# A change to a kernel

A Trainium2 kernel in raw Bass. Each change is traced through the code before it is run; then its result is given, and at the end why.

## The inputs

From the reference program:

~~~python
D_MODEL = 1024
BATCH = 1
SEQ = 256
DEPTH = 2
N_MEM = 256
N_EVEN = (DEPTH + 1) // 2
N_ODD = DEPTH // 2
EPS = 1e-6
ROPE_THETA = 10000.0
GLA_HEADS = 4
GLA_DK = D_MODEL // 16
GLA_DV = D_MODEL // 8
GLA_GATE_RANK = 16
GLA_TAU = 16.0
GLA_CHUNK = 64
SB_HEADS = 8
SB_DH = D_MODEL // 16
SB_Q_BLOCK = 128
MOBA_HEADS = 8
MOBA_DH = D_MODEL // 16
MOBA_BLOCK = 256
MOBA_TOPK = 3
MOBA_Q_BLOCK = 64
RG_WIDTH = D_MODEL // 2
RG_BLOCKS = 8
RG_BDIM = RG_WIDTH // RG_BLOCKS
RG_CONV = 4
RG_C = 8.0
XA_HEADS = 4
XA_DH = D_MODEL // 8
PEER_HEADS = 8
PEER_NKEYS = 128
PEER_N = PEER_NKEYS * PEER_NKEYS
PEER_DQ = D_MODEL // 4
PEER_TOPK = 16
PEER_T_BLOCK = 128
EVEN_WIDTHS = (GLA_HEADS * GLA_DK, GLA_HEADS * GLA_DK, GLA_HEADS * GLA_DV, GLA_HEADS * GLA_DV,
               GLA_GATE_RANK, SB_HEADS * SB_DH, SB_HEADS * SB_DH, SB_HEADS * SB_DH)
EVEN_IN = sum(EVEN_WIDTHS)
EVEN_OUT = GLA_HEADS * GLA_DV + SB_HEADS * SB_DH
ODD_IN = sum(ODD_WIDTHS)
~~~

The reference program's inputs, by name, type and shape:

~~~text
x: float32 [1, 256, 1024]
mem: float32 [1, 256, 1024]
positions: int32 [1, 256]
ev_norm: float32 [1, 1024]
ev_w_in: float32 [1, 1024, 3088]
ev_gla_gate_up: float32 [1, 16, 256]
ev_gla_gate_b: float32 [1, 256]
ev_gla_out_norm: float32 [1, 128]
ev_w_out: float32 [1, 1024, 1024]
od_norm: float32 [1, 1024]
od_w_in: float32 [1, 1024, 2560]
od_q_norm: float32 [1, 64]
od_k_norm: float32 [1, 64]
od_conv_w: float32 [1, 4, 512]
od_conv_b: float32 [1, 512]
od_gate_a_w: float32 [1, 8, 64, 64]
od_gate_a_b: float32 [1, 512]
od_gate_x_w: float32 [1, 8, 64, 64]
od_gate_x_b: float32 [1, 512]
od_lambda: float32 [1, 512]
od_w_out: float32 [1, 1024, 1024]
xa_norm: float32 [2, 1024]
xa_mem_norm: float32 [2, 1024]
xa_wq: float32 [2, 1024, 512]
xa_wkv: float32 [2, 1024, 1024]
xa_q_norm: float32 [2, 128]
xa_k_norm: float32 [2, 128]
xa_wo: float32 [2, 512, 1024]
ffn_norm: float32 [2, 1024]
peer_wq: float32 [2, 1024, 2048]
peer_subkeys: float32 [2, 8, 2, 128, 128]
peer_u: float32 [2, 16384, 1024]
peer_v: float32 [2, 16384, 1024]
~~~

## The kernel

This version passes the check below. Parts that the changes do not touch are left out, as marked.

~~~python
import math
from contextlib import ExitStack
import concourse.bass as bass
import numpy as np
from concourse import mybir
D = 1024
T = 256
M = 256
P = 128
KC = D // P
TT = T // P
LAYERS = 2
# ... lines 13 to 24 left out
PAIRS = PE_H * PE_K
EV = dict(gq=0, gk=256, gv=512, gr=1024, gg=1536, sq=1552, sk=2064, sv=2576)
# ... lines 27 to 32 stand in the diff
                  ("gate_b", 2), ("gla_out_norm", 1), ("mo_q_norm", 1), ("mo_k_norm", 1),
# ... lines 34 to 39 left out
CONSTS = {}
# ... lines 41 to 45 left out
SLOTS = 8
UNITS = PAIRS * TT
# ... lines 48 to 51 left out
FIRST_FROM = (-108, -4)
# ... lines 53 to 65 stand in the diff
    return len(EARLY_HEADS) + 1 + (l * UNITS + u - PAIRS) // PAIRS
def lists_ready(l, u):
    if l == 0 and u < PAIRS:
        return groups_routed(l, u)
    return len(EARLY_HEADS) + 1 + (l * UNITS + u - PAIRS) // 32
def level_pairs(t):
    r = list(level_range(t))
    return [r[i:i + 2] for i in range(0, len(r), 2)]
# ... lines 74 to 79 left out
def constants():
    c = np.zeros((P, NCONST), np.float32)
    def put(name, a):
        at, n = CONSTS[name]
# ... lines 84 to 89 left out
    for m in range(P):
        half = m % 64 // 32
# ... lines 92 to 103 left out
def weight_blocks(d):
# ... lines 105 to 119 left out
    for t in range(TT):
# ... lines 121 to 125 left out
def ring_places(blocks):
# ... lines 127 to 151 stand in the diff
    jobs = [(44, f"out{e}.0"), (48, f"out{e}.1"), (53, f"mean_xa{e}"), (56, f"xq{e}"), (61, f"xqn{e}"),
            (64, f"xs{e}.0"), (64, f"xs{e}.1"), (68, f"xt{e}.0"), (68, f"xt{e}.1"), (70, f"xm{e}"),
            (72, f"xo{e}.0"), (74, f"xo{e}.1"), (77, f"mean_ffn{e}"), (80, f"pq{e}.0")]
    if l == t == 0:
        jobs += [(82, f"pq{e}.h"), (83, f"ps{e}.0")]
    jobs += [(84, f"pq{e}.1"), (85, f"ps{e}.{'0' if l or t else 'h'}"), (85, f"xr{e}.0"), (88, f"pq{e}.2"), (89, f"ps{e}.1"),
             (89, f"xr{e}.1"), (92, f"pq{e}.3"), (93, f"ps{e}.2"), (97, f"ps{e}.3")]
    return jobs
# ... lines 160 to 187 left out
def trunk(nc, d, out_d):
# ... lines 189 to 192 left out
    BLOCKS = weight_blocks(d)
    AT = {name: b for b, (name, _, _) in enumerate(BLOCKS)}
    PLACE = ring_places(BLOCKS)
    with ExitStack() as ctx:
        def sb(name, shape, dt=F):
            return ctx.enter_context(nc.sbuf_tensor(name, shape, dt))
        def sem(name):
            return ctx.enter_context(nc.semaphore(name))
        xT = sb("xT", [P, KC, T])
        hT = sb("hT", [P, KC, T])
# ... lines 203 to 205 left out
        ring = sb("ring", [P, RING, BLOCK])
        arena = sb("arena", [P, 16384])
# ... lines 208 to 228 left out
        def const(name):
            at, n = CONSTS[name]
            return cst[:, at:at + n]
        def vec(name):
            at, n = VECS[name]
# ... lines 234 to 247 left out
        slot = [arena[:, j * 2 * D:(j + 1) * 2 * D] for j in range(SLOTS)]
        yrow = late[:, D:2 * D]
        dots = red[:, PAIRS:2 * PAIRS]
# ... lines 251 to 256 stand in the diff
        hh = heads_of(h_flat[:, 0:1024])
        mixh = heads_of(late[:, 0:1024])
        sqh, sqf = heads_of(sqb[:, 0:1024]), heads_of(h_flat[:, 1024:2048])
        FIRST = [(arena[:, 0:BLOCK], arena[:, BLOCK:2 * BLOCK]), (ring[:, 2, :], spare)]
        sqT = [heads_of(f[:, 1536:2048]) for f, _ in FIRST]
        skT = [heads_of(xrow[:, 1, 0:512]), heads_of(FIRST[1][0][:, 2048:2560])]
        sv = [xrow[:, 1, 512:1024], FIRST[1][0][:, 2560:3072]]
        gqk = [heads_of(f[:, 0:512]) for f, _ in FIRST]
        gv = [yrow[:, 0:512], FIRST[1][0][:, 512:1024]]
# ... lines 266 to 270 left out
        go, gsq, groot = [f[:, 2048:2560] for f, _ in FIRST], [f[:, 2560:3072] for f, _ in FIRST], [s[:, 0:512] for _, s in FIRST]
# ... lines 272 to 299 left out
        diag = level_flat.rearrange('p (n m) -> p n m', m=P)[:, 0:DIAGS, :]
# ... lines 301 to 307 stand in the diff
        masks_in = sem("masks_in")
# ... lines 309 to 328 left out
        half_sq, half_root, half_ready = ([sem(f"half_{what}_{at}") for at in ("mix", "xa", "ffn")]
# ... lines 330 to 341 left out
        gathered = [sem(f"gathered{j}") for j in range(SLOTS)]
# ... lines 343 to 347 left out
        stored = sem("stored")
        block = ctx.enter_context(nc.Block())
        def full(eng, name):
            b, n = JOB[name]
            eng.wait_ge(psum_full[b], n + 1)
            return psum[:, b, :]
        def bank_free(name):
            return psum_free[JOB[name][0]]
        def copied(eng, *names):
            for name in names:
                b, n = JOB[name]
                eng.wait_ge(psum_free[b], n + 1)
        def half(ap, t):
            return ap[:, :, t * P:(t + 1) * P]
# ... lines 362 to 365 left out
        KIND = {"ev": 0, "od": 0, "xa": 1, "ffn": 2}
# ... lines 367 to 374 left out
        def slot_of(u):
            return (u + 1) % SLOTS
        def landed(eng, l, u):
            eng.wait_ge(gathered[slot_of(u)], 16 * (l * UNITS // SLOTS + u // SLOTS + 1))
        def taken(eng, l, u):
            for r in range(2):
                eng.wait_ge(expert_mm[r], l * UNITS + u + 1)
        @block.sync
        def _(sp):
            at, _ = CONSTS["levels"]
            sp.dma_start(half(xT, 0), d["xT"][0]).then_inc(in_x, 16)
            sp.dma_start(cst[:, 0:2 * P], d["consts"][:, 0:2 * P]).then_inc(in_small, 16)
            sp.dma_start(vecs[:], d["vecs"]).then_inc(in_small, 16)
            def load(b):
                name, src, _ = BLOCKS[b]
                s, _, before = PLACE[b]
                if before is not None:
# ... lines 392 to 398 stand in the diff
            sp.dma_start(gate_up[:], d["gate_up"]).then_inc(in_gate, 16)
            load(1)
            sp.dma_start(cst[:, 2 * P:at], d["consts"][:, 2 * P:at]).then_inc(in_rest, 16)
            load(2)
            load(3)
            sp.dma_start(cst[:, at:NCONST], d["consts"][:, at:NCONST]).then_inc(in_mem, 16)
            sp.dma_start(memT[:], d["memT"]).then_inc(in_mem, 16)
            sp.dma_start(half(xT, 1), d["xT"][1]).then_inc(in_mem, 16)
            sp.dma_start(w_rg[:], d["rg_gates"]).then_inc(in_mem, 16)
            sp.dma_start(sinT[:].bitcast(I32), d["positions"].to_broadcast([P, T])).then_inc(in_mem, 16)
            for b in range(RING, len(BLOCKS)):
                load(b)
                if BLOCKS[b][0] == "out010":
                    full(sp, f"zr.1.{sb_rounds(1) - 1}")
                    sp.dma_start(masks[1], d["consts"][:, at:NCONST]).then_inc(masks_in, 16)
                for l in range(LAYERS):
                    for t in range(TT):
                        if BLOCKS[b][0] == f"pq{l}{t}0":
# ... lines 417 to 425 stand in the diff
            clock = [FIRST_FROM[0]]
            def until(g):
                while clock[0] <= g:
                    yield
# ... lines 430 to 435 left out
                return psum[:, b, :], psum_full[b]
# ... lines 437 to 448 stand in the diff
                                  const("swap") if b else ident)
                    last.then_inc(done, 1)
            def experts(l, t, fronts, previous=None):
# ... lines 452 to 457 stand in the diff
                        for r in range(2):
                            rows_in = slice(64 * r, 64 * r + 64)
                            col = 64 * (r ^ b)
                            last = mm(acc[b][0][col:col + 64], diag[rows_in, u % DIAGS, rows_in],
                                      v[rows_in, b * BANK:(b + 1) * BANK], k == 0, k == PAIRS - 1)
                            if b == 1:
# ... lines 464 to 472 stand in the diff
                    pe.sem_inc(done, 1)
            def column_means(name, l, t):
                kind = KIND[name]
                o, done = job(f"mean_{name}{l}{t}" if kind else f"mean_{name}.{t}")
                for c in range(KC):
                    if c % 4 == 0:
                        pe.wait_ge(half_sq[kind], 2 * (2 * l + t) + c // 4 + 1)
                    last = mm(o[:, 0:P], ones, (sqf if name == "ev" else sqh)[:, c, :], c == 0, c == KC - 1)
                last.then_inc(done, 1)
            def features4(name, block_name, width, col, src, nk, beats, norm=None, between=None):
                for j in range(4):
                    yield from until(beats[j])
                    if j == 0:
                        o, done = job(name)
                        w = weights(block_name, width)
                    for k in range(nk):
                        if norm and j == 0:
                            pe.wait_ge(half_ready[norm[0]], KC * norm[1] + k + 1)
                        last = mm(o[:, j * P:(j + 1) * P], w[:, k, col + j * P:col + (j + 1) * P], src[:, k, :],
                                  k == 0, k == nk - 1)
                    if j == 3:
                        last.then_inc(done, 1)
                    if between and j in between:
                        yield from between[j]()
            def rows4(name, block_name, first):
                for k in range(KC):
                    if k % 2 == 0:
                        yield from until(first + k // 2)
                    if k == 0:
                        o, done = job(name)
                        w = weights(block_name)
# ... lines 504 to 531 stand in the diff
                    return slice(c, c + P)
                def rows_of(h):
                    return slice(64 * (h % 2), 64 * (h % 2) + 64)
# ... lines 535 to 541 stand in the diff
                        for i, h in mine:
# ... lines 543 to 549 stand in the diff
                        rem = soft[p % 2]
# ... lines 551 to 558 left out
                    if p:
                        pe.wait_ge(sb_wt, sb_count(t, p - 1))
                        if p == 1:
                            copied(pe, f"sv.{t}")
                        o, done = job(f"so.{t}.{p - 1}")
                        for i, h in enumerate(sb_heads(t, p - 1)):
                            for kt in range(tiles):
                                last = mm(o[rows_of(h), i * P:(i + 1) * P], sv[kt][:, h * 64:(h + 1) * 64],
# ... lines 567 to 574 stand in the diff
                    last = mm(o[:, a * P:(a + 1) * P], gate_up[:, a * P:(a + 1) * P], ggT[t][0:GLA_RANK, :])
# ... lines 576 to 580 left out
                for j, levels in enumerate(level_pairs(t)):
# ... lines 582 to 598 left out
                for h in range(4):
                    a, par = h // 2, h % 2
# ... lines 601 to 609 left out
            def memory0():
# ... lines 611 to 614 left out
                mm(o[:, 0:T], ones, red[:]).then_inc(done, 1)
# ... lines 616 to 626 left out
                for i in range(2):
                    yield from until(g + 36)
# ... lines 629 to 635 stand in the diff
                            w = weights("xv0")
# ... lines 637 to 639 left out
            def memory1():
                at = MEMORY_FROM
# ... lines 642 to 668 left out
            def later(t):
                g = LATER_FROM[t]
                def beats(first):
                    return [g + first + j for j in range(4)]
# ... lines 673 to 743 left out
            def tail(l, t):
                g, q = tail_from(l, t), 2 * l + t
                e = f"{l}{t}"
                def beats(first, step=1):
                    return [g + first + j // (2 if step == 0 else 1) for j in range(4)]
# ... lines 749 to 759 left out
                yield from features4(f"xq{e}", f"xq{e}", 512, 0, hh, KC, beats(56), (KIND["xa"], q))
# ... lines 761 to 764 left out
                yield from until(g + 64)
# ... lines 766 to 772 stand in the diff
                        last = mm(o[:, i * M:(i + 1) * M], xqh[:, 2 * j + i, :], knT[:, 2 * j + i, :])
# ... lines 774 to 776 left out
                for j in range(2):
# ... lines 778 to 781 left out
                            last = nc.tensor.transpose(o[:, c:c + P], xph[:, 2 * j + i, m * P:(m + 1) * P], ident)
# ... lines 783 to 788 stand in the diff
                        last = mm(o[:, h * P:(h + 1) * P], vM[:, m, h * P:(h + 1) * P], xpth[:, h, m, :], m == 0, m == 1)
# ... lines 790 to 792 left out
                for b in range(2):
                    yield from features4(f"xo{e}.{b}", f"xo{e}", 1024, 512 * b, oh, XA_H, beats(72 + 2 * b, 0))
# ... lines 795 to 810 left out
                def first_heads():
                    w = weights(f"pq{e}0")
                    for i, part in enumerate(("0", "h")):
                        o, done = job(f"pq{e}.{part}")
                        for j in range(2):
                            for k in range(KC):
                                if i == j == 0:
                                    pe.wait_ge(half_ready[KIND["ffn"]], KC * q + k + 1)
# ... lines 819 to 859 left out
        def _(act):
            count = [0]
            clock = [FIRST_FROM[0]]
            def until(g):
                while clock[0] <= g:
                    yield
# ... lines 866 to 875 left out
            def copy_out(name, dst, scale=1.0):
# ... lines 877 to 882 left out
                fn(dst, o, ACT.Copy, scale=scale).then_inc(bank_free(name), 1)
            def squares(name, l, t, i):
                dst = (sqf if name == "ev" else sqh)[:, 4 * i:4 * i + 4, :]
                fn(dst, half(xT, t)[:, 4 * i:4 * i + 4, :], ACT.Square).then_inc(half_sq[KIND[name]], 1)
            def root(name, job_name):
                o = full(act, job_name)
                fn(rstdh[:], o[:, 0:P], ACT.Ln, scale=1.0 / D, bias=EPS).then_inc(bank_free(job_name), 1)
                copied(act, job_name)
                fn(rstdh[:], rstdh[:], ACT.Exp, scale=-0.5).then_inc(half_root[KIND[name]], 1)
# ... lines 892 to 902 left out
            def exponentials(first, n, of):
                act.wait_ge(top_ready, of + 1)
                fn(top[:, first:first + n, :], top[:, first:first + n, :], ACT.Exp).then_inc(top_exp, 1)
            def rows_out(l, t, before):
                if before:
                    full(act, f"back{before[0]}.{before[1]}.1")
                for b in range(2):
                    o = full(act, f"acc{l}.{t}.{b}")
                    fn(yrow[:, b * BANK:(b + 1) * BANK], o, ACT.Copy).then_inc(bank_free(f"acc{l}.{t}.{b}"), 1)
            def gates_ready(l, u):
                act.wait_ge(routed, groups_routed(l, u))
            def experts(l, t, fronts, closed):
# ... lines 915 to 925 stand in the diff
                    gates_ready(l, u)
                    fn(gains[:, r:r + 1], gelus[:, r:r + 1], ACT.Copy, scale=gateT[:, u:u + 1]).then_inc(gain_done, 1)
                    act.wait_ge(gain_done, l * UNITS + u + 1)
# ... lines 929 to 933 left out
                    clock[0] = l * UNITS + u + 1
# ... lines 935 to 941 stand in the diff
                    act.wait_ge(in_x, 16)
                squares("ev", 0, t, 0)
# ... lines 944 to 967 stand in the diff
                    if p:
                        full(act, f"so.{t}.{p - 1}")
                    fn(stick[:, 0:width], o[:, 0:width], ACT.Exp).then_inc(bank_free(f"zr.{t}.{p}"), 1)
                def soften(p):
                    o = full(act, f"zs.{t}.{p}")
                    a = soft[p % 2][:, 0:width]
                    if p >= 2:
                        full(act, f"zr.{t}.{p - 2}")
# ... lines 976 to 978 left out
                def mixed(p):
                    h = sb_heads(t, p)
                    r, n = slice(64 * (h[0] % 2), 64 * (h[0] % 2) + 64), len(h)
                    o = full(act, f"so.{t}.{p}")
# ... lines 983 to 989 stand in the diff
                        weigh(p - 1)
# ... lines 991 to 1000 stand in the diff
# ... lines 1001 to 1003 left out
                for i, m in enumerate(LEVELS):
# ... lines 1005 to 1013 left out
# ... lines 1014 to 1020 stand in the diff
                o = full(act, f"go.{t}")
                link(fn(go[t], o, ACT.Copy))
                fn(gsq[t], o, ACT.Square).then_inc(bank_free(f"go.{t}"), 1)
# ... lines 1024 to 1026 left out
                o = full(act, f"gn.{t}")
                fn(groot[t], o, ACT.Ln, scale=1.0 / GLA_DV, bias=EPS).then_inc(bank_free(f"gn.{t}"), 1)
                copied(act, f"gn.{t}")
                fn(groot[t], groot[t], ACT.Exp, scale=-0.5).then_inc(gla_root, 1)
            def memory0():
# ... lines 1032 to 1035 left out
                for q in range(4):
                    fn(sqb[:, 2 * q * T:(2 * q + 2) * T], flat(memT[:, 2 * q:2 * q + 2, :]), ACT.Square).then_inc(squared, 1)
# ... lines 1038 to 1043 left out
                fn(rstd[:], o[:, 0:T], ACT.Ln, scale=1.0 / D, bias=EPS).then_inc(bank_free("norm_mem"), 1)
# ... lines 1045 to 1056 left out
                act.wait_ge(tables, 1)
# ... lines 1058 to 1064 stand in the diff
                for i in range(2):
                    yield from until(at + 4 * i + 4)
                    copy_out(f"xk1.{i}", knT[:, 2 * i:2 * i + 2, :])
                    key_squares(1, i)
                yield from until(at + 10)
# ... lines 1070 to 1074 left out
            def later(t):
# ... lines 1076 to 1086 left out
                for i, name in enumerate(("mq", "mk")):
                    yield from until(g + 19 + 4 * i)
                    if i == 1:
                        act.wait_ge(lam_b, 1)
                        for j, gate in enumerate(("ga", "gx")):
# ... lines 1092 to 1095 left out
                            ins.then_inc(bank_free(f"{gate}.{t}"), 1)
# ... lines 1097 to 1139 left out
            def tail(l, t):
# ... lines 1141 to 1182 left out
                for n in range(4):
# ... lines 1184 to 1186 left out
                    else:
                        for i, part in enumerate(("0", "h")):
# ... lines 1189 to 1199 stand in the diff
            def laters():
                for t in range(TT):
                    yield from later(t)
            first = [mixer(0), breaking(0), gla(0), memory0(), tail(0, 0)]
            ahead = [mixer(1), breaking(1), gla(1), tail(0, 1), memory1(), laters()]
            for c in range(FIRST_FROM[0], 0):
                clock[0] = c + 1
# ... lines 1207 to 1215 left out
        def _(dve):
            V = nc.vector
            count = [0]
            clock = [FIRST_FROM[0]]
            def until(g):
                while clock[0] <= g:
                    yield
# ... lines 1223 to 1230 left out
            def normed(name, l, t):
                dve.wait_ge(half_root[KIND[name]], 2 * l + t + 1)
                gain = vec(f"{name}_norm" if KIND[name] == 0 else f"{name}_norm{l}")
                for c in range(KC):
                    V.scalar_tensor_tensor(hh[:, c, :], half(xT, t)[:, c, :], gain[:, c:c + 1], rstdh[:], ALU.mult, ALU.mult)\
                        .then_inc(half_ready[KIND[name]], 1)
# ... lines 1237 to 1247 left out
            def best_keys(l, t, first, n):
# ... lines 1249 to 1257 left out
                def src(h):
# ... lines 1259 to 1344 left out
            def softmax(t, first, n, of):
                dve.wait_ge(top_exp, of + 1)
                e, d_ = top[:, first:first + n, :], small[:, 48 + first:48 + first + n]
                link(V.tensor_reduce(d_, e, X, ALU.add))
                link(V.reciprocal(d_, d_))
                V.tensor_tensor(gateT[:, t * PAIRS + PE_K * first:t * PAIRS + PE_K * (first + n)]
                                .rearrange("p (h k) -> p h k", k=PE_K), e,
                                d_.rearrange("p (h o) -> p h o", o=1).to_broadcast([P, n, PE_K]), ALU.mult)\
                    .then_inc(routed, 1)
# ... lines 1354 to 1376 left out
            def route_early(first, heads, n):
                if n == 0:
                    best_keys(0, 0, 2 * first, 2 * heads)
                elif n == 1:
                    candidates(0, first, heads)
                    best_pairs(first, heads)
                elif n == 2:
                    ranks(first, heads)
                else:
                    chosen(0, 0, first, heads)
# ... lines 1387 to 1399 stand in the diff
                    for f in fronts:
                        next(f, None)
            def mixer(t):
                g = FIRST_FROM[t]
                yield from until(g + 6)
# ... lines 1405 to 1413 stand in the diff
                    .to_broadcast([P, heads, width])
                def by_head(x):
                    return x[:, 0:heads * width].rearrange("p (h n) -> p h n", n=width)
                def remain(p):
                    o = full(dve, f"zs.{t}.{p}")
                    dve.wait_ge(sb_soft, sb_count(t, p))
                    a = by_head(soft[p % 2])
                    V.scalar_tensor_tensor(a, by_head(o), 0.0, a, ALU.max, ALU.add).then_inc(bank_free(f"zs.{t}.{p}"), 1)
                    copied(dve, f"zs.{t}.{p}")
                    V.scalar_tensor_tensor(a, a, -1.0, past, ALU.mult, ALU.mult).then_inc(sb_rem, 1)
                def mask(p):
                    copied(dve, f"zr.{t}.{p}")
# ... lines 1426 to 1432 stand in the diff
                        mask(p - 1)
# ... lines 1434 to 1440 stand in the diff
                    if i == 0:
                        copied(dve, f"qk.{t}")
# ... lines 1443 to 1454 left out
                def scores(j, levels):
                    for par in range(2):
                        name = f"lv.{t}.{j}.{par}"
                        o = full(dve, name)
                        for n, i in enumerate(levels):
                            s = heads_of(o[:, 2 * n * P:2 * (n + 1) * P])
                            if i == 0:
                                ins = V.tensor_copy(far[t][:, par], s)
                            else:
                                mask = masks[t][:, (i - 1) * P:i * P].bitcast(I32).rearrange("p (o q) -> p o q", o=1)\
                                    .to_broadcast([P, 2, P])
                                ins = V.copy_predicated(attn[t][:, par], mask, s)
                            if i != levels[-1]:
# ... lines 1468 to 1474 stand in the diff
                    .then_inc(bank_free(f"gate.{t}"), 1)
# ... lines 1476 to 1502 left out
                for j in range(len(todo) + 2):
                    if j < len(todo):
                        for n, i in enumerate(todo[j]):
                            yield from until(g + 31 + 2 * j + n)
                            if n == 0 and j:
                                full(dve, f"lv.{t}.{j - 1}.0")
                                full(dve, f"lv.{t}.{j - 1}.1")
# ... lines 1510 to 1513 left out
                        settle()
# ... lines 1515 to 1521 stand in the diff
                yield from until(g + 48)
                dve.wait_ge(gla_root, t + 1)
                link(V.scalar_tensor_tensor(go[t], go[t], vec("gla_out_norm"), groot[t], ALU.mult, ALU.mult))
                V.scalar_tensor_tensor(late[:, 0:512], go[t], 0.5, gden[t], ALU.mult, ALU.mult).then_inc(gla_out, 1)
            def rotary_angles():
                ang, kk, tmp = cosT[:], FIRST[0][1][:, 512:512 + T], FIRST[0][1][:, 768:768 + T]
# ... lines 1528 to 1541 left out
            def memory0():
# ... lines 1543 to 1548 left out
                sq = [sqb[:, c * T:(c + 1) * T] for c in range(KC)]
# ... lines 1550 to 1552 left out
                V.tensor_tensor(red[:], red[:], sq[KC - 1], ALU.add).then_inc(summed, 1)
# ... lines 1554 to 1575 left out
            def memory1():
                at = MEMORY_FROM
# ... lines 1578 to 1685 left out
            def tail(l, t):
# ... lines 1687 to 1713 left out
                for n in range(18 if q else 0):
                    yield from until(g + 87 + 2 * n)
                    route_late(l, t, n)
                    if n == 14:
                        softmax(t, 0, PE_H, len(EARLY_HEADS) + q - 1)
                if q == 0:
                    yield from until(g + 86)
# ... lines 1721 to 1726 stand in the diff
                    yield from later(t)
            first = [mixer(0), breaking(0), gla(0), memory0(), tail(0, 0)]
            ahead = [mixer(1), breaking(1), gla(1), tail(0, 1), memory1(), laters()]
            for c in range(FIRST_FROM[0], 0):
                clock[0] = c + 1
                for f in first + ahead:
                    next(f, None)
            closed = []
            for l in range(LAYERS):
                for t in range(TT):
# ... lines 1737 to 1739 left out
            copied(dve, "back1.1.0", "back1.1.1")
        @block.gpsimd
        def _(pool):
            for l in range(LAYERS):
# ... lines 1744 to 1749 stand in the diff
                                                 bass.IndirectOffsetOnAxis(ap=idxT[:, u:u + 1], axis=0))\
                        .then_inc(gathered[slot_of(u)], 16)
def kernel(**inputs):
    from concourse import bacc
    from concourse.bass_utils import run_bass_kernel_spmd
    a = {k: np.asarray(v) for k, v in inputs.items()}
    def columns(v, n=P):
        return np.ascontiguousarray(v.reshape(-1, n).T)
    def cols(w, at, n=512):
# ... lines 1759 to 1762 left out
    def put(name, v):
        at, n = VECS[name]
# ... lines 1765 to 1806 left out
    for l in range(LAYERS):
        arrays[f"xk{l}"], arrays[f"xv{l}"] = cols(a["xa_wkv"][l], 0), cols(a["xa_wkv"][l], 512)
# ... lines 1809 to 1811 left out
# ... lines 1812 to 1819 stand in the diff
~~~

## The check

Each version is built for the chip and then run in the instruction-level simulator with its race detector on. The run must end, and the outputs must be finite and agree with the reference within bounds. A version can fail by a data race, a semaphore race, a deadlock, NaN or inf, wrong values, a read of memory that it has not written, or a refusal by the build. The simulator fills memory that was never written with NaN and refuses most reads of bytes that still belong to an earlier tile. The race detector takes semaphore waits and drains, with what follows from them, as order. Queue order serves between TensorE's matmuls and transposes, except in the row-tile case below; on another engine it does not order a compute instruction's write after an earlier compute instruction's read, whatever the distance. It also counts as data races, when nothing orders them, two engines on one PSUM bank and 32-partition quadrant, reads included; two matmuls from different row tiles of one tiling mode into one bank and quadrant; and two Pool instructions in which different Q7 cores both read or both write the same 16 partitions, the cores being counted from each operand's start partition. A wait on an engine's compute instruction covers its earlier compute instructions. Most reads of SBUF or PSUM bytes last written under another tensor's name are refused, padding included.

## Change 1, to the kernel above

~~~diff
--- before.py
+++ after.py
@@ -27,6 +27,7 @@
 OD = dict(mq=0, mk=512, mv=1024, rx=1536, rg=2048)
 RING = 4
 BLOCK = 4096
+AHEAD_PLACES = dict(pq001=2, pq002=4, pq003=1)
 VECS = {}
 for _name, _n in (("ev_norm", KC), ("od_norm", KC), ("xa_norm0", KC), ("xa_norm1", KC),
                   ("xa_mem_norm0", KC), ("xa_mem_norm1", KC), ("ffn_norm0", KC), ("ffn_norm1", KC),
@@ -53,13 +54,19 @@
 NORM_AHEAD = (0, 9)
 MEMORY_FROM = 100
 LATER_FROM = (PAIRS, 2 * PAIRS)
-TAIL_LAG = 4
+TAIL_LAG = (4, 6)
+PLAN = (dict(sq=6, sk=8, a_unit=2, sv=10, qk=14, gg=18, gate=21, gv=20, gr=24, sb=12, gla=0, gv_out=26, gr_out=30),
+        dict(sq=6, sk=10, a_unit=1, sv=14, qk=18, gg=22, gate=25, gv=26, gr=32, sb=16, gla=2, gv_out=31, gr_out=37))
+ROUTE_AT = {1: (2, 0), 4: (2, 1), 7: (2, 2), 10: (2, 3), 13: (4, 0), 17: (6, 0), 21: (4, 1), 24: (6, 1), 44: (4, 2),
+            46: (4, 3), 48: (6, 2), 50: (6, 3)}
+GATES_AT = {9: 2, 46: 3, 50: 4}
+GATES_LAG = 3
 LATER_RING = 3
 FRONT_BANKS = 4
 MO_ORDER = (0, 2, 1, 3, 4, 6, 5, 7)
 EARLY_HEADS = ((0, 1), (1, 1), (2, 2), (4, 2), (6, 2))
 def tail_from(l, t):
-    return LATER_FROM[t] if l else FIRST_FROM[t] + TAIL_LAG
+    return LATER_FROM[t] if l else FIRST_FROM[t] + TAIL_LAG[t]
 def groups_routed(l, u):
     if l == 0 and u < PAIRS:
         return 1 + [first + n > u // PE_K for first, n in EARLY_HEADS].index(True)
@@ -127,25 +134,27 @@
     last, uses, places = {}, {}, []
     names = [name for name, _, _ in blocks]
     early, late = names.index("xq00"), names.index("od_rx0")
-    for b in range(len(blocks)):
+    for b, name in enumerate(names):
         s = b % RING if b < early else b % 2 if b < late else (b - late) % LATER_RING
+        s = AHEAD_PLACES.get(name, s)
         places.append((s, uses.get(s, 0), last.get(s)))
         uses[s] = uses.get(s, 0) + 1
         last[s] = b
     return places
 def first_jobs(t):
-    slots = [(6, 0, "sq"), (8, 0, "sk"), (10, 0, "sv"), (14, 0, "qk"), (18, 0, "gg"), (20, 0, "gv"),
-             (21, 2, "gate"), (24, 0, "gr")]
+    plan = PLAN[t]
+    slots = [(plan[n], 0, n) for n in ("sq", "sk", "sv", "qk", "gg", "gv")] + [(plan["gate"], 2, "gate"), (plan["gr"], 0, "gr")]
     slots = [(s, r, f"{n}.{t}") for s, r, n in slots]
     for p in range(sb_rounds(t)):
-        slots += [(12 + 4 * p, 1, f"zs.{t}.{p}"), (15 + 4 * p, 1, f"zr.{t}.{p}"), (19 + 4 * p, 1, f"so.{t}.{p}")]
-    slots += [(32 + 2 * j, 2, f"lv.{t}.{j}.{par}") for j in range(len(level_pairs(t))) for par in range(2)]
-    slots += [(43, 2, f"go.{t}"), (45, 2, f"gn.{t}")]
+        slots += [(plan["sb"] + at + 4 * p, 1, f"{n}.{t}.{p}") for at, n in ((0, "zs"), (3, "zr"), (7, "so"))]
+    g = plan["gla"]
+    slots += [(g + 32 + 2 * j, 2, f"lv.{t}.{j}.{par}") for j in range(len(level_pairs(t))) for par in range(2)]
+    slots += [(g + 43, 2, f"go.{t}"), (g + 45, 2, f"gn.{t}")]
     if t == 0:
         slots += [(24, 3, "norm_mem"), (28, 3, "xk0.0"), (30, 3, "xk0.1"), (36, 3, "xkn0.0"), (36, 3, "xkn0.1"), (42, 3, "xv0.0"),
                   (57, 3, "xv0.1")]
         slots += [(FIRST_FROM[n] - NORM_AHEAD[n] + 1 - FIRST_FROM[0], 5 * n, f"mean_ev.{n}") for n in range(TT)]
-    slots += [(s + TAIL_LAG, 4, n) for s, n in tail_jobs(0, t)]
+    slots += [(s + TAIL_LAG[t], 4, n) for s, n in tail_jobs(0, t)]
     return [n for _, _, n in sorted(slots, key=lambda x: x[:2])]
 def tail_jobs(l, t):
     e = f"{l}{t}"
@@ -251,6 +260,7 @@
         def heads_of(ap):
             return ap.rearrange("p (a t) -> p a t", t=P)
         spare = ring[:, LATER_RING, :]
+        places = [ring[:, s, :] for s in range(RING)] + [arena[:, 3 * BLOCK:4 * BLOCK]]
         mem_flat = memT[:].rearrange("p c t -> p (c t)")
         h_flat = hT[:].rearrange("p c t -> p (c t)")
         level_flat = const("levels")
@@ -301,7 +311,7 @@
         psum = ctx.enter_context(nc.psum_tensor("psum", [P, BANKS, BANK], F))
         psum_full = [sem(f"psum_full{b}") for b in range(BANKS)]
         psum_free = [sem(f"psum_free{b}") for b in range(BANKS)]
-        w_loaded = [sem(f"w_loaded{b}") for b in range(RING)]
+        w_loaded = [sem(f"w_loaded{b}") for b in range(RING + 1)]
         in_x, in_small = sem("in_x"), sem("in_small")
         in_gate = sem("in_gate")
         in_rest, in_mem = sem("in_rest"), sem("in_mem")
@@ -392,7 +402,7 @@
                     full(sp, BLOCKS[before][2])
                 if s == 2 and b > AT["xv1"]:
                     sp.wait_ge(k_norm, 4)
-                dst = ring[:, s, :].rearrange("p (k n) -> p k n", n=src.shape[2])
+                dst = places[s].rearrange("p (k n) -> p k n", n=src.shape[2])
                 sp.dma_start(dst, src).then_inc(w_loaded[s], 16)
             load(0)
             sp.dma_start(w_gg[:], d["ev_gg"]).then_inc(in_gate, 16)
@@ -417,9 +427,11 @@
                             full(sp, f"out{l}{t}.1")
                             sp.dma_start(sub_a, d["subkeys"][l][:, 0:1024]).then_inc(sub_loaded, 16)
                             sp.dma_start(sub_b, d["subkeys"][l][:, 1024:2048]).then_inc(sub_loaded, 16)
-            copied(sp, "back1.1.0", "back1.1.1")
-            sp.dma_start(out_d, xT[:]).then_inc(stored, 16)
-            sp.wait_ge(stored, 16)
+            for t in range(TT):
+                for b in range(2):
+                    copied(sp, f"back1.{t}.{b}")
+                    sp.dma_start(out_d[t, b], half(xT, t)[:, 4 * b:4 * b + 4, :]).then_inc(stored, 16)
+            sp.wait_ge(stored, 64)
         @block.tensor
         def _(pe):
             opened = [0] * BANKS
@@ -437,12 +449,12 @@
             def weights(name, shape3=None):
                 s, n, _ = PLACE[AT[name]]
                 pe.wait_ge(w_loaded[s], 16 * (n + 1))
-                return ring[:, s, :].rearrange("p (k n) -> p k n", n=shape3 or 512)
+                return places[s].rearrange("p (k n) -> p k n", n=shape3 or 512)
             def mm(out, lhsT, rhs, start=True, stop=True):
                 return nc.tensor.matmul(out, lhsT, rhs, start=start, stop=stop)
             def back(l, t):
-                copied(pe, f"acc{l}.{t}.0", f"acc{l}.{t}.1")
                 for b in range(2):
+                    copied(pe, f"acc{l}.{t}.{b}")
                     o, done = job(f"back{l}.{t}.{b}")
                     for c in range(4):
                         last = mm(o[:, c * P:(c + 1) * P], yrow[:, (4 * b + c) * P:(4 * b + c + 1) * P],
@@ -452,6 +464,10 @@
                 acc = [job(f"acc{l}.{t}.{b}") for b in range(2)]
                 for k in range(PAIRS):
                     u = t * PAIRS + k
+                    if u or l:
+                        clock[0] = l * UNITS + u + 1
+                        for f in fronts:
+                            next(f, None)
                     pe.wait_ge(weighed, l * UNITS + u + 1)
                     v = slot[slot_of(u)][:, D:2 * D]
                     for b in range(2):
@@ -464,9 +480,10 @@
                                 last.then_inc(expert_mm[r], 1)
                     if previous and k == BACK_LAG + 1:
                         back(*previous)
-                    clock[0] = l * UNITS + u + 1
-                    for f in fronts:
-                        next(f, None)
+                    if u == l == 0:
+                        clock[0] = 1
+                        for f in fronts:
+                            next(f, None)
                 for r in range(2):
                     pe.wait_ge(expert_mm[r], l * UNITS + (t + 1) * PAIRS)
                 for o, done in acc:
@@ -504,28 +521,28 @@
                     last = mm(o, hh[:, k, :], w[:, k, :], k == 0, k == KC - 1)
                 last.then_inc(done, 1)
             def mixer(t):
-                g = FIRST_FROM[t]
+                g, plan = FIRST_FROM[t], PLAN[t]
                 def beats(first, per_unit=1):
                     return [g + first + j // per_unit for j in range(4)]
                 yield from until(g - NORM_AHEAD[t] + 1)
                 if t == 0:
                     pe.wait_ge(in_small, 32)
                 column_means("ev", 0, t)
-                yield from features4(f"sq.{t}", f"ev_sq{t}", 512, 0, hh, KC, beats(6, 2), (KIND["ev"], t))
-                yield from features4(f"sk.{t}", f"ev_sk{t}", 512, 0, hh, KC, beats(8, 2))
-                yield from rows4(f"sv.{t}", f"ev_sv{t}", g + 10)
-                yield from features4(f"qk.{t}", f"ev_qk{t}", 512, 0, hh, KC, beats(14))
-                yield from until(g + 18)
+                yield from features4(f"sq.{t}", f"ev_sq{t}", 512, 0, hh, KC, beats(plan["sq"], plan["a_unit"]), (KIND["ev"], t))
+                yield from features4(f"sk.{t}", f"ev_sk{t}", 512, 0, hh, KC, beats(plan["sk"], plan["a_unit"]))
+                yield from rows4(f"sv.{t}", f"ev_sv{t}", g + plan["sv"])
+                yield from features4(f"qk.{t}", f"ev_qk{t}", 512, 0, hh, KC, beats(plan["qk"]))
+                yield from until(g + plan["gg"])
                 if t == 0:
                     pe.wait_ge(in_gate, 32)
                 o, done = job(f"gg.{t}")
                 for k in range(KC):
                     last = mm(o[0:GLA_RANK, 0:P], w_gg[:, k, :], hh[:, k, :], k == 0, k == KC - 1)
                 last.then_inc(done, 1)
-                yield from rows4(f"gv.{t}", f"ev_gv{t}", g + 20)
-                yield from features4(f"gr.{t}", f"ev_gr{t}", 512, 0, hh, KC, beats(24))
+                yield from rows4(f"gv.{t}", f"ev_gv{t}", g + plan["gv"])
+                yield from features4(f"gr.{t}", f"ev_gr{t}", 512, 0, hh, KC, beats(plan["gr"]))
             def breaking(t):
-                g = FIRST_FROM[t]
+                g = FIRST_FROM[t] + PLAN[t]["sb"]
                 tiles = t + 1
                 def columns_of(i, kt):
                     c = (i * tiles + kt) * P
@@ -535,7 +552,7 @@
                 for p in range(sb_rounds(t) + 1):
                     mine = list(enumerate(sb_heads(t, p)))
                     if p < sb_rounds(t):
-                        yield from until(g + 12 + 4 * p)
+                        yield from until(g + 4 * p)
                         if p == 0:
                             copied(pe, f"sq.{t}", f"sk.{t}")
                         o, done = job(f"zs.{t}.{p}")
@@ -543,7 +560,7 @@
                             for kt in range(tiles):
                                 last = mm(o[:, columns_of(i, kt)], skT[kt][rows_of(h), h // 2, :], sqT[t][rows_of(h), h // 2, :])
                         last.then_inc(done, 1)
-                    yield from until(g + 15 + 4 * p)
+                    yield from until(g + 3 + 4 * p)
                     if p < sb_rounds(t):
                         pe.wait_ge(sb_rem, sb_count(t, p))
                         o, done = job(f"zr.{t}.{p}")
@@ -567,8 +584,8 @@
                                           stick[:, columns_of(i, kt)], kt == 0, kt == t)
                         last.then_inc(done, 1)
             def gla(t):
-                g = FIRST_FROM[t]
-                yield from until(g + 21)
+                g = FIRST_FROM[t] + PLAN[t]["gla"]
+                yield from until(FIRST_FROM[t] + PLAN[t]["gate"])
                 copied(pe, f"gg.{t}")
                 o, done = job(f"gate.{t}")
                 for a in range(2):
@@ -629,7 +646,7 @@
                     pe.wait_ge(k_sq, i + 1)
                     o, done = job(f"xkn0.{i}")
                     mm(o, ones, key_tmp[0][:, 0, i * 512:(i + 1) * 512]).then_inc(done, 1)
-                for i, slots in ((0, (42, 43, 45, 47)), (1, (57, 57, 64, 65))):
+                for i, slots in ((0, (42, 43, 45, 47)), (1, (57, 57, 66, 70))):
                     for k in range(KC):
                         yield from until(g + slots[k // 2])
                         if k == 0:
@@ -766,7 +783,6 @@
                 pe.wait_ge(xq_norm, q + 1)
                 if t == 0:
                     pe.wait_ge(k_norm, 2 * l + 2)
-                    copied(pe, f"xv{l}.0", f"xv{l}.1")
                 for j in range(2):
                     o, done = job(f"xs{e}.{j}")
                     for i in range(2):
@@ -783,6 +799,8 @@
                     last.then_inc(done, 1)
                 yield from until(g + 70)
                 copied(pe, f"xt{e}.0", f"xt{e}.1")
+                if t == 0:
+                    copied(pe, f"xv{l}.0", f"xv{l}.1")
                 o, done = job(f"xm{e}")
                 for h in range(XA_H):
                     for m in range(2):
@@ -915,11 +933,8 @@
                 for k in range(PAIRS):
                     u = t * PAIRS + k
                     r = u % SLOTS
-                    if l == t == 0 and k == 0:
-                        exponentials(0, 1, 0)
-                        exponentials(1, 1, 1)
-                    if l == t == 0 and k % 8 == 0 and 0 < k < 32:
-                        exponentials(k // 4, 2, k // 8 + 1)
+                    if l == t == 0 and k in GATES_AT:
+                        exponentials(*EARLY_HEADS[GATES_AT[k]], GATES_AT[k])
                     act.wait_ge(dotted, l * UNITS + u + 1)
                     fn(gelus[:, r:r + 1], dots[:, k:k + 1], ACT.Gelu).then_inc(gelu_done, 1)
                     act.wait_ge(gelu_done, l * UNITS + u + 1)
@@ -935,7 +950,7 @@
                     for f in fronts:
                         next(f, None)
             def mixer(t):
-                g = FIRST_FROM[t]
+                g, plan = FIRST_FROM[t], PLAN[t]
                 yield from until(g - NORM_AHEAD[t])
                 if t == 0:
                     load_table(EXP_LN_SET)
@@ -944,24 +959,24 @@
                 squares("ev", 0, t, 1)
                 yield from until(g - NORM_AHEAD[t] + 2)
                 root("ev", f"mean_ev.{t}")
-                yield from until(g + 8)
+                yield from until(g + plan["sk"] + plan["a_unit"] % 2)
                 copy_out(f"sq.{t}", sqT[t], SB_D ** -0.5)
-                yield from until(g + 11)
+                yield from until(g + plan["sv"] + 1)
                 copy_out(f"sk.{t}", skT[t])
-                yield from until(g + 15)
+                yield from until(g + plan["sv"] + 5)
                 copy_out(f"sv.{t}", sv[t])
-                yield from until(g + 19)
+                yield from until(g + plan["qk"] + 5)
                 o = full(act, f"qk.{t}")
                 fn(gqk[t][:, 0:2, :], heads_of(o[:, 0:256]), ACT.Copy, scale=GLA_DK ** -0.5)
                 fn(gqk[t][:, 2:4, :], heads_of(o[:, 256:512]), ACT.Copy).then_inc(bank_free(f"qk.{t}"), 1)
-                yield from until(g + 20)
+                yield from until(g + plan["gg"] + 2)
                 copy_out(f"gg.{t}", ggT[t][0:GLA_RANK, :])
-                yield from until(g + 26)
+                yield from until(g + plan["gv_out"])
                 copy_out(f"gv.{t}", gv[t])
-                yield from until(g + 30)
+                yield from until(g + plan["gr_out"])
                 copy_out(f"gr.{t}", grT[t])
             def breaking(t):
-                g = FIRST_FROM[t]
+                g = FIRST_FROM[t] + PLAN[t]["sb"]
                 width = SB_H // sb_rounds(t) * (t + 1) * P
                 def weigh(p):
                     o = full(act, f"zr.{t}.{p}")
@@ -983,7 +998,7 @@
                     fn(mixh[r, 4 + h[0] // 2:4 + h[0] // 2 + n, :], heads_of(o[r, 0:n * P]), ACT.Copy)\
                         .then_inc(bank_free(f"so.{t}.{p}"), 1)
                 for p in range(sb_rounds(t) + 1):
-                    yield from until(g + 14 + 4 * p)
+                    yield from until(g + 2 + 4 * p)
                     if t:
                         load_table(EXP_LN_SET)
                     if p:
@@ -991,10 +1006,10 @@
                     if p < sb_rounds(t):
                         soften(p)
                     if p:
-                        yield from until(g + 17 + 4 * p)
+                        yield from until(g + 5 + 4 * p)
                         mixed(p - 1)
             def gla(t):
-                g = FIRST_FROM[t]
+                g = FIRST_FROM[t] + PLAN[t]["gla"]
                 yield from until(g + 26)
                 copied(act, f"gate.{t}")
                 link(fn(gl[t], gy[t], ACT.Abs))
@@ -1014,7 +1029,7 @@
                     e = e.rearrange("p a (n m) -> p (a n) m", m=2 * m)
                     fn(e[:, :, m:], e[:, :, m:], ACT.Exp, scale=1.0 / GLA_TAU).then_inc(decay_ready, 1)
                     fn(e[:, :, :m], e[:, :, :m], ACT.Exp, scale=-1.0 / GLA_TAU).then_inc(decay_ready, 1)
-                yield from until(g + 34)
+                yield from until(g + 34 + PLAN[t]["gla"])
                 copied(act, f"gr.{t}")
                 fn(gden[t], grT[t], ACT.Tanh, scale=0.5).then_inc(gla_gate, 1)
                 yield from until(g + 45)
@@ -1058,7 +1073,7 @@
                 fn(sinT[:], sinT[:], ACT.Sin).then_inc(tables, 1)
                 fn(cosT[:], cosT[:], ACT.Sin).then_inc(tables, 1)
                 load_table(EXP_LN_SET)
-                yield from until(g + 66)
+                yield from until(g + 72)
                 copy_out("xv0.1", vM[:, 1, :])
             def memory1():
                 at = MEMORY_FROM
@@ -1189,11 +1204,15 @@
                             o = full(act, f"pq{e}.{part}")
                             fn(qph[:, 0, 2 * i:2 * i + 2, :], heads_of(o[:, 2 * i * P:2 * (i + 1) * P]), ACT.Copy)\
                                 .then_inc(bank_free(f"pq{e}.{part}"), 1)
+                    if q == 0 and n == 1:
+                        exponentials(0, 1, 0)
                     yield from until(g + 86 + 4 * n)
                     if n in (1, 2):
                         copy_out(f"xr{e}.{n - 1}", xrow[:, t, (n - 1) * BANK:n * BANK])
                     if q or n:
                         copy_out(f"ps{e}.{n}", lateh[:, n * BANK:(n + 1) * BANK])
+                    if q == 0 and n == 1:
+                        exponentials(1, 1, 1)
                 if q:
                     yield from until(g + 115)
                     exponentials(0, PE_H, len(EARLY_HEADS) + q - 1)
@@ -1387,13 +1406,11 @@
             def experts(l, t, fronts, closed):
                 for k in range(PAIRS):
                     unit(l, t * PAIRS + k)
-                    if l == t == 0 and k == 1:
-                        softmax(0, 0, 1, 0)
-                        softmax(0, 1, 1, 1)
-                    if l == t == 0 and k % 8 == 1 and 1 < k < 32:
-                        softmax(0, k // 8 * 2, 2, k // 8 + 1)
-                    if l == t == 0 and k % 2 == 1 and k < 24:
-                        route_early(2 + k // 8 * 2, 2, k % 8 // 2)
+                    if l == t == 0 and k - GATES_LAG in GATES_AT:
+                        of = GATES_AT[k - GATES_LAG]
+                        softmax(0, *EARLY_HEADS[of], of)
+                    if l == t == 0 and k in ROUTE_AT:
+                        route_early(ROUTE_AT[k][0], 2, ROUTE_AT[k][1])
                     if closed and k == BACK_LAG + 4:
                         add_back(*closed[-1])
                     clock[0] = l * UNITS + t * PAIRS + k + 1
@@ -1405,9 +1422,11 @@
                 if t == 0:
                     dve.wait_ge(in_small, 32)
                     dve.wait_ge(in_x, 16)
+                else:
+                    full(dve, "pq00.3")
                 normed("ev", 0, t)
             def breaking(t):
-                g = FIRST_FROM[t]
+                g = FIRST_FROM[t] + PLAN[t]["sb"]
                 heads = SB_H // sb_rounds(t)
                 width = (t + 1) * P
                 past = (const("past")[:, P:3 * P] if t else const("past")[:, 0:P]).rearrange("p (o n) -> p o n", o=1)\
@@ -1426,7 +1445,7 @@
                     w = by_head(stick)
                     V.scalar_tensor_tensor(w, w, 1.0, past, ALU.min, ALU.mult).then_inc(sb_wt, 1)
                 for p in range(sb_rounds(t) + 1):
-                    yield from until(g + 15 + 4 * p)
+                    yield from until(g + 3 + 4 * p)
                     if p == t == 0:
                         dve.wait_ge(in_rest, 16)
                     if p:
@@ -1434,7 +1453,7 @@
                     if p < sb_rounds(t):
                         remain(p)
             def gla(t):
-                g = FIRST_FROM[t]
+                g = FIRST_FROM[t] + PLAN[t]["gla"]
                 def operands(i):
                     m = LEVELS[i]
                     dve.wait_ge(decay_ready, decay_count(t, i))
@@ -1468,7 +1487,7 @@
                                 link(ins)
                         ins.then_inc(bank_free(name), 1)
                         copied(dve, name)
-                yield from until(g + 23)
+                yield from until(FIRST_FROM[t] + PLAN[t]["gate"] + 2)
                 o = full(dve, f"gate.{t}")
                 step(V.tensor_scalar(gy[t][:, 0, :], o[:, 0:P], vec("gate_b")[:, 0:1], None, ALU.add))
                 V.tensor_scalar(gy[t][:, 1, :], o[:, P:2 * P], vec("gate_b")[:, 1:2], None, ALU.add)\
@@ -1515,7 +1534,7 @@
                     if j >= 1 and j - 1 < len(todo):
                         yield from until(g + 33 + 2 * j)
                         scores(j - 1, todo[j - 1])
-                    if j == 2:
+                    if j == (4 if t else 2):
                         dve.wait_ge(gla_gate, t + 1)
                         step(V.scalar_tensor_tensor(gden[t], gden[t], 1.0, grT[t], ALU.add, ALU.mult))
                 dve.sem_inc(scores_in, 1)
@@ -1721,6 +1740,8 @@
                     for head in range(2):
                         for n in range(4):
                             route_early(head, 1, n)
+                    for head in range(2):
+                        softmax(0, head, 1, head)
                     copied(dve, "xr00.0", "xr00.1")
             def laters():
                 for t in range(TT):
@@ -1744,6 +1765,8 @@
                 for u in range(UNITS):
                     if u % PE_K == 0:
                         pool.wait_ge(idx_ready, lists_ready(l, u))
+                    if l == 0 and slot_of(u) == 3 * SLOTS // 4 and u < SLOTS:
+                        full(pool, "pq00.2")
                     if l or u >= SLOTS:
                         taken(pool, l, u - SLOTS)
                     nc.gpsimd.indirect_dma_start(slot[slot_of(u)], None, d["experts"],
@@ -1812,8 +1835,8 @@
     nc = bacc.Bacc("TRN2", target_bir_lowering=False, num_devices=1)
     d = {n: nc.dram_tensor(f"in_{n}", x.shape, mybir.dt.from_np(x.dtype), kind="ExternalInput").ap()
          for n, x in arrays.items()}
-    out_d = nc.dram_tensor("out_0", (P, KC, T), mybir.dt.float32, kind="ExternalOutput").ap()
+    out_d = nc.dram_tensor("out_0", (TT, 2, P, 4, P), mybir.dt.float32, kind="ExternalOutput").ap()
     trunk(nc, d, out_d)
     r = run_bass_kernel_spmd(nc, [{f"in_{n}": x for n, x in arrays.items()}], core_ids=[0])
     y = r.results[0]["out_0"]
-    return np.ascontiguousarray(y.transpose(1, 0, 2).reshape(D, T).T).reshape(1, T, D)
+    return np.ascontiguousarray(y.transpose(0, 4, 1, 3, 2)).reshape(1, T, D)
~~~

### Trace

1. Hunks in order.
- `AHEAD_PLACES`: pq001 goes to place 2, pq002 to a new place 4, pq003 to place 1.
- `TAIL_LAG`, `PLAN`, `ROUTE_AT`, `GATES_AT`: new beats. `tail_from`, `first_jobs` and `tail_jobs` offsets follow, hence the PSUM job order.
- `places` adds `arena[:, 3 * BLOCK:4 * BLOCK]`; `w_loaded` grows by one semaphore.
- The output is four DMAs by (t, b); `stored` ends at 64.
- PE: `back` waits per half, fronts move ahead of the unit, xv0.1 runs at beats 57, 57, 66, 70, and its `copied` moves from xs to xm.
- ACT: exponentials are retimed, and two of them move into the tail; copies follow `PLAN`.
- DVE: softmax and routing are retimed, a wait on pq00.3 is added before `normed("ev", 0, 1)`, and two softmaxes move into the tail.
- Pool: waits for pq00.2 before one gather. Host: the output is reshaped.

2. Place 4. The arena has 16384 columns, so place 4 is 12288:16384. A slot is 2·1024 columns, so these are slots 6 and 7. `slot_of(u)=(u+1)%8` gives slot 6 at u=5 and slot 7 at u=6. Does a gather overwrite pq002 before PE has read it? `slot_of(u) == 3 * SLOTS // 4 and u < SLOTS` is true at u=5, where Pool does `full(pool, "pq00.2")`. The gather of u=6 is issued later on that queue, so it has passed the same wait. The job name fits `pq{e}.2`. u=13 and later wait through `taken`. Gathers of u=0..4 use slots 1..5, below column 12288. PE waits on `w_loaded[4]` at 16. The printed early views, `FIRST[0]`, end at column 8192; the views at lines 272-299 are left out.

3. Place 2 is `ring[:, 2, :]`, which is `FIRST[1][0]`. Can mixer(1) write it while pq001 is still needed? sqT[1], skT[1], gqk[1] and gv[1] come from matmuls on hh after `normed("ev", 0, 1)`. That now follows `full(dve, "pq00.3")`. PE is in order, so pq00.1 and pq00.2 have been read by then, and hh as well. PE waits for `half_ready`, and ACT copies after `full`. The chain orders every printed write to that block.

4. Place 1 and the ring. `last` and `uses` are updated after the override, so `before` and the semaphore count follow the real place. A later place-2 block beyond xv1 still waits `k_norm` 4. Whether some SP wait now stands ahead of a block that PE needs first depends on the block list, which is left out.

5. Output. `back1.t.b` covers chunks 4b..4b+3 of half t; `copied(sp, ...)` precedes each DMA. Four DMAs of 16 give 64, and only the total is waited on. The host shape is (t, b, p, c, token), transposed by (0,4,1,3,2) to (t, token, b, c, p). The feature is (4b+c)·128+p, which is the order of xT. Sound.

6. `back`. `rows_out` copies acc b into half b of `yrow` and frees that bank; `back` half b reads only columns (4b+c)·P. Waiting per half is enough.

7. PE fronts before the unit. At u=l=0 the old place is kept; at u=1 clock is 2, then unit 1. Last trip: clock 512, then unit 511. No front is skipped. Now `back` comes after the fronts of its beat. The bank table for those jobs is left out.

8. xv0.1. Its job opens at beat 57 and its last matmul is at 70; ACT copies at 72. In the job list follow mean_xa00 (57), xq00 (60), xqn00 (65), xs00.0 (68). PE reaches xs00.0 at -104+64=-40, before xv0.1's last matmuls at -108+70=-38. Does xs00.0 take xv0.1's bank? With a strict cycle of four banks it would, and PE would wait for a copy of its own later work. `FRONT_BANKS = 4` is printed, but whether that cycle holds before unit 0, while the accumulator banks are idle, is in left-out lines. This remains open. The data need is met: xm, at beat 74, holds `copied(pe, f"xv{l}.0", f"xv{l}.1")`, and xs reads only xqh and knT.

9. Tail exponentials on ACT. `exponentials(0, 1, 0)` waits for top_ready 1. DVE gives it in `route_early(0, 1, n)`, which needs ps00.0, and so qph from ACT at n=0, already issued. Head 1 needs ps00.h, from pq00.h, also copied at n=0. The second exponential comes after the xr00.0 and ps00.1 copies, whose input pq00.1 is copied before the first one. DVE routes both heads before its first `softmax`, so top_ready 2 does not depend on top_exp. No cycle.

10. Routing in units. Heads 2-3: routes after DVE units 1, 4, 7, 10; ACT exponentials at 9; DVE softmax after unit 12. Heads 4-5: 13, 21, 44, 46, with 46 and 49. Heads 6-7: 17, 24, 48, 50, with 50 and 53. Gates are needed at units 32, 64 and 96, all later. ACT at 9 could stall for DVE after unit 10 only if top_ready came from the last route step; the increment and the body of `unit` are left out. The order of increments is 2, 3, 4 as the `of` indices demand.

11. Does `breaking(1)` write `mixh` only after the last `best_keys`? ACT's first `mixed` for t=1 is at -4+16+9=21, after so.1.0, which waits `sb_wt` from DVE's mask at 19. The last `best_keys` is after unit 17, earlier on DVE, so that wait covers it; it takes its scores from `lateh`, not from `mixh`.

12. PLAN for t=1. sv opens at 14 and is copied at 19; gv runs 26..29 and is copied at 31; gr runs 32..35 and is copied at 37. `gla` shifts by 2 and `breaking` by 16 on all three engines alike. The gden step moves to j=4 on DVE, keeping its `gla_gate` wait.

13. Weighing. The riskiest new access is pq002 in slots 6 and 7, closed by `full(pool, "pq00.2")`; pq001 is closed by `full(dve, "pq00.3")`. The printed lines show no unordered access and no wrong value. A deadlock through xv0.1's bank is the main doubt, resting on unprinted allocation. The forecast is a pass, with hang as the first alternative.

Verdict before the run: it passes the check (chance of passing: 62 in 100).

### Result

The version passed the check. It also gave the right result on a Trainium2 chip.

## Why change 1 passed

A near version failed with a data race:

~~~text
RaceCondition: Single-core race (core 0)
WRITE(hT) without proper synchronization with prior op READ(hT) which is PE instruction #596, but this WRITE is only synchronized with PE instructions through #575.
Prior Instruction I-940 :  PE Matmult out=[dt.float32@psum_set+3456:[[4096, 128], [1, 128]]] in=[dt.float32@hT_set:[[2048, 128], [1, 128]], dt.float32@ring_set+4480:[[16384, 128], [1, 128]]] start_tensor_calc=True stop_tensor_calc=False tile_size=(128, 128) tile_position=(0, 0) 
[cut]
~~~

From that version to this one:

~~~diff
--- before.py
+++ after.py
@@ -1423,4 +1423,6 @@
                     dve.wait_ge(in_small, 32)
                     dve.wait_ge(in_x, 16)
+                else:
+                    full(dve, "pq00.3")
                 normed("ev", 0, t)
             def breaking(t):
~~~

The easiest place to break was `hh`, the first 1024 columns of `hT`. On DVE `normed("ev", 0, 1)` rewrites it, while the tail's `pq00` matmuls on PE still read it. The mean it waits for, through `half_root`, opens on PE at beat -4-9+1 = -12, the beat at which `pq00.3` is planned (-104+92 = -12), so that wait need not cover all of the job. `full(dve, "pq00.3")` does.

The near version lacks only that line. Its message names a write of `hT` against PE #596, ordered only through #575. The weight at ring column 4480 is 4096+384: place 1, which `AHEAD_PLACES` gives to pq003, feature group j=3. The output 3456 is 6·512+384, the same group. So the read is very likely the first matmul of that group in `pq00.3`; the writing instruction is cut off.

Before the change the order came indirectly. DVE's `softmax(0, 0, 1, 0)` at k=1 waited for ACT exponentials at k=0, issued after ACT's copy of `ps00.3` at beat -6, likely fed by `pq00.3`. The change moves those exponentials into the tail, ahead of that copy, and the order goes. The deciding rule is the check's: semaphore waits and what follows from them order engines. The Trainium skill agrees that engines synchronise only through semaphores.

The trace in hindsight. Step 3 decided it: the wait on `pq00.3` covers `hh` "as well". Steps 9 and 10 did not notice that moving the exponentials removed the earlier order.

Step 12 is false in "`breaking` by 16 on all three engines alike": its base is 16, but the old beats held 12, so it moves by 4. The same sentence has `gla` shifting by 2 alike, yet ACT's Tanh goes from 34 to 34+2+2 = 38.

Steps 4, 7, 8, 9 and 10 rested partly on left-out lines. The pass settles the doubts of steps 4, 8 and 10 for the simulator; the result on the chip was right too. The message's bank 6 also shows a job outside the first four banks.

To carry over. When a change moves waiting instructions earlier on one engine, list the older reads that their waits ordered indirectly before a later overwrite of the same buffer, and find the wait that now covers the last such read.
